# A change to a kernel

A Trainium2 kernel in raw Bass. Each change is traced through the code before it is run; then its result is given, and at the end why.

## The inputs

From the reference program:

~~~python
D_MODEL = 1024
BATCH = 1
SEQ = 512
DEPTH = 1
DEC_BATCH = 8
DEC_SEQ = 8
PAST_LEN = 1024
PAGE_SIZE = 128
HEAD_DIM = 64
N_Q_HEADS = 8
N_KV_HEADS = 2
GQA_GROUP = N_Q_HEADS // N_KV_HEADS
ATTN_WIDTH = N_Q_HEADS * HEAD_DIM
WINDOW = 128
ATTN_BLOCK = WINDOW
ROPE_THETA = 10000.0
N_GMLP_HEADS = 8
GMLP_HEAD_DIM = 64
GMLP_WIDTH = N_GMLP_HEADS * GMLP_HEAD_DIM
CHUNK = 128
MIX_WIDTH = ATTN_WIDTH + GMLP_WIDTH
Q_END = ATTN_WIDTH
K_END = Q_END + N_KV_HEADS * HEAD_DIM
V_END = K_END + N_KV_HEADS * HEAD_DIM
GU_END = V_END + GMLP_WIDTH
IN_WIDTH = GU_END + GMLP_WIDTH
N_MEM = 256
MEM_HEADS = 4
MEM_HEAD_DIM = 64
MEM_WIDTH = MEM_HEADS * MEM_HEAD_DIM
PEER_HEADS = 8
N_KEYS = 128
N_EXPERTS = N_KEYS * N_KEYS
PEER_TOPK = 16
D_KEY = 256
D_HALF = D_KEY // 2
PEER_BLOCK = 128
EPS = 1e-6
NEG_INF = -1e30
kernel_name = 'hymba_swa_sgu_peer_decode_step'
~~~

The reference program's inputs, by name, type and shape:

~~~text
x_prompt: float32 [1, 512, 1024]
x_sample: float32 [8, 8, 1024]
mem_prompt: float32 [1, 256, 1024]
cache_swa_k: float32 [1, 8, 128, 2, 64]
cache_swa_v: float32 [1, 8, 128, 2, 64]
cache_mem_k: float32 [1, 8, 256, 4, 64]
cache_mem_v: float32 [1, 8, 256, 4, 64]
g_mix: float32 [1, 1024]
w_in: float32 [1, 1024, 1792]
attn_sinks: float32 [1, 8]
g_sgu: float32 [1, 8, 64]
w_spatial: float32 [1, 8, 128, 128]
b_spatial: float32 [1, 8, 128]
g_attn_out: float32 [1, 512]
g_gmlp_out: float32 [1, 512]
w_out: float32 [1, 1024, 1024]
g_cross: float32 [1, 1024]
g_mem: float32 [1, 1024]
w_cq: float32 [1, 1024, 256]
w_mk: float32 [1, 1024, 256]
w_mv: float32 [1, 1024, 256]
w_co: float32 [1, 256, 1024]
g_ffn: float32 [1, 1024]
w_peer_q: float32 [1, 1024, 2048]
peer_sub_keys: float32 [1, 8, 2, 128, 128]
peer_u: float32 [1, 16384, 1024]
peer_v: float32 [1, 16384, 1024]
g_final: float32 [1024]
~~~

## The kernel

This version passes the check below. Parts that the changes do not touch are left out, as marked.

~~~python
from contextlib import ExitStack
import numpy as np
import concourse.bass as bass
from concourse import mybir
F32 = mybir.dt.float32
BF16 = mybir.dt.bfloat16
U32 = mybir.dt.uint32
ALU = mybir.AluOpType
ACT = mybir.ActivationFunctionType
AX_X = mybir.AxisListType.X
P = 128
D = 1024
KD = D // P
TILES = 5
NTOK = TILES * P
SAMPLES, SAMPLE_LEN = 8, 8
NS = SAMPLES * SAMPLE_LEN
PAST = 1024
HD = 64
HEADS, KV, GROUP = 8, 2, 4
NMEM = 256
MHEADS = 4
PHEADS, NKEYS, TOPK = 8, 128, 16
# ... lines 24 to 26 left out
BLOCKS = 4 + 4 * PHEADS
RING = 4
INW = 1792
def shape_tables():
# ... lines 31 to 39 left out
    gather = np.zeros((P, 2, P))
# ... lines 41 to 44 left out
    half = HD // 2
# ... lines 46 to 48 left out
    rot = np.concatenate([np.cos(ang), np.cos(ang), -np.sin(ang), np.sin(ang)], -1)
# ... lines 50 to 64 left out
def hybrid_step(nc, I, O):
    ctx = ExitStack()
    with ctx:
        def sb(name, n, dt=F32):
            return ctx.enter_context(nc.sbuf_tensor(name, [P, n], dt))
        def sem(name):
            return ctx.enter_context(nc.semaphore(name))
        x_res = sb("x_res", TILES * D)
        xT = sb("xT", KD * NTOK)
        A = sb("A", 16384)
        R = sb("R", 24960)
        ident = sb("ident", P)
        band = sb("band", 2 * P)
        eps = sb("eps", 1)
        iota = sb("iota", TOPK)
        headsel = sb("headsel", 4)
        gather = sb("gather", 2 * P)
        g_sgu = sb("g_sgu", 512)
        gains = sb("gains", 48)
        sinks = sb("sinks", HEADS)
        sinks_s = sb("sinks_s", KV)
        bias_p, bias_s = gains[:, 32:40], gains[:, 40:48]
        stat = sb("stat", 96)
        ps = ctx.enter_context(nc.psum_tensor("ps", [P, 8 * 512], F32))
        def bank(n, w=512, k=1):
            return ps[:, n * 512:n * 512 + w]
        def v3(ap, a):
            return ap.rearrange("p (a b) -> p a b", a=a)
        def xr(t):
            return x_res[:, bass.ds(t * D, D)] if not isinstance(t, int) else x_res[:, t * D:(t + 1) * D]
        xTv = v3(xT[:, :], KD)
        w_in = v3(A[:, 0:KD * INW], KD)
        rot = v3(A[:, 14336:14336 + TILES * P], TILES)
        tmp = A[:, 15872:16384]
# ... lines 99 to 122 stand in the diff
            return R[:, PB + t * INW + a:PB + t * INW + b]
        mem_x = v3(R[:, PB:PB + 2048], 2)
        mem_T = v3(R[:, PB + 2048:PB + 4096], KD)
        w_mk = v3(R[:, PB + 4096:PB + 6144], KD)
        w_mv = v3(R[:, PB + 6144:PB + 8192], KD)
        mk = v3(R[:, PB + 8192:PB + 8704], 2)
        w_cq = v3(R[:, 17152:19200], KD)
        mkT = v3(R[:, 21120:21632], 2)
        mv = v3(R[:, 21760:22272], 2)
        kT = R[:, 22272:22912]
        xs = [R[:, 22912:23936], R[:, 23936:24960]]
        kmT = R[:, 0:4096].rearrange("p (b c k) -> p b c k", b=SAMPLES, c=2)
# ... lines 135 to 139 left out
        kmem = R[:, PB:PB + 4096].rearrange("p (b c k) -> p b c k", b=SAMPLES, c=2)
        vmem = R[:, PB + 4096:PB + 8192].rearrange("p (b c k) -> p b c k", b=SAMPLES, c=2)
# ... lines 142 to 147 left out
        oT_l = v3(band[:, :], 2)
        o_l = gather[:, :]
        xn = R[:, 0:5120]
        u_ring = [R[:, 5120 + i * D:5120 + (i + 1) * D] for i in range(RING)]
        v_ring = [R[:, 9216 + i * D:9216 + (i + 1) * D] for i in range(RING)]
# ... lines 153 to 167 left out
        idx = v3(R[:, 24192:24256].bitcast(U32), 4)
# ... lines 169 to 190 left out
        ssq_f = stat[:, 80:85]
        rstd_f = stat[:, 85:90]
        ld_tab, ld_mem, ld_wmkv, ld_small = (sem(n) for n in ("ld_tab", "ld_mem", "ld_wmkv", "ld_small"))
        ld_x = [sem(f"ld_x{t}") for t in range(TILES)]
        ld_win = [sem(f"ld_win{c}") for c in range(4)]
# ... lines 196 to 202 stand in the diff
        std_ready = sem("std_ready")
        xs_ready = sem("xs_ready")
        tr_done = sem("tr_done")
        xT_ready = sem("xT_ready")
        chain_v = sem("chain_v")
        chain_a = sem("chain_a")
        mkv_done, mkv_out, mkT_done, mkT_out = (sem(n) for n in ("mkv_done", "mkv_out", "mkT_done", "mkT_out"))
        pq_done, pkv_done, pgu_done, pgv_done = (sem(n) for n in ("pq_done", "pkv_done", "pgu_done", "pgv_done"))
        q_out, kv_out, gu_out, gv_out = (sem(n) for n in ("q_out", "kv_out", "gu_out", "gv_out"))
        w_masked, wT_done, wT_out = (sem(n) for n in ("w_masked", "wT_done", "wT_out"))
# ... lines 213 to 236 left out
        u_landed = [sem(f"u_landed{i}") for i in range(RING)]
        v_landed = [sem(f"v_landed{i}") for i in range(RING)]
        u_used, v_used = sem("u_used"), sem("v_used")
        gelu_ready, coef_ready, diag_ready, acc_added = (
            sem(n) for n in ("gelu_ready", "coef_ready", "diag_ready", "acc_added"))
        apart_v, apart_p = sem("apart_v"), sem("apart_p")
        fin_std, fin_y = sem("fin_std"), sem("fin_y")
        block = ctx.enter_context(nc.Block())
        N_MIX, N_MRG, N_CRS = 2, 7, 12
        G_MIX, G_MEM, G_MRG, G_CRS = range(4)
# ... lines 247 to 254 left out
            def chain(ins):
                count(ins)
                hold()
            return chain, count, hold, state
        def run_blocks(eng, one):
# ... lines 260 to 264 left out
            for b in range(33, BLOCKS + 1):
                one(b, b % 4, b < BLOCKS, True)
# ... lines 267 to 272 left out
        def beside(b, k, step, ffn):
            if not isinstance(b, int) or b > 4:
# ... lines 275 to 281 left out
            return (b + 4) // 8, (b + 4) % 8
        @block.sync
        def _(sp):
            def load(dst, src, s):
                sp.dma_start(dst, src).then_inc(s, 16)
# ... lines 287 to 311 stand in the diff
                store(O[f"swa_{name}_s"][0, :, 0:P - SAMPLE_LEN].rearrange("b w h d -> b (w h d)"),
                      I[f"cache_swa_{name}"][0, :, SAMPLE_LEN:P].rearrange("b w h d -> b (w h d)"))
            sp.wait_ge(mkv_out, 4)
            for j in range(2):
                store(O["mem_k"][0, 0, j * P:(j + 1) * P].rearrange("m h d -> m (h d)"), mk[:, j, :])
                store(O["mem_v"][0, 0, j * P:(j + 1) * P].rearrange("m h d -> m (h d)"), mv[:, j, :])
            sp.wait_ge(pgv_done, TILES)
            sp.wait_ge(kv_out, TILES)
# ... lines 320 to 330 stand in the diff
                    store(O[f"swa_{name}_s"][0, b, P - SAMPLE_LEN:P].rearrange("w h d -> w (h d)"),
                          proj(0, a, a + P)[b * 8:(b + 1) * 8])
            sp.wait_ge(gvn_out, 1)
            store(O["sgu_v"][0].rearrange("b t h d -> (b t) (h d)"), proj(0, 1280, 1792)[0:NS])
            sp.wait_ge(sgu_out, TILES)
            sp.wait_ge(attn_out, TILES)
            load(w_pq, I["w_peer_q"][0].rearrange("(k p) n -> p k n", p=P), ld_wpq)
            sp.wait_ge(xs_ready, N_CRS)
            sp.wait_ge(stored, 16 * len(STORES))
            for b in range(SAMPLES):
                load(kmem[:, b], I["cache_mem_k"][0, b].rearrange("(c p) h d -> p c (h d)", p=P), ld_mcache)
                load(vmem[:, b], I["cache_mem_v"][0, b].rearrange("(c p) h d -> p c (h d)", p=P), ld_mcache)
            sp.wait_ge(kmT_done, 4)
            load(sk_raw, I["peer_sub_keys"][0].rearrange("h c k d -> k (h c) d"), ld_sk)
            sp.wait_ge(c_sc, 1)
            load(w_co, I["w_co"][0].rearrange("(k p) n -> p k n", p=P), ld_wco)
            sp.wait_ge(xn_ready, TILES)
            load(g_fin, I["g_final"].rearrange("(a d) -> a d", a=1).broadcast_to([P, D]), ld_fin)
            for t in range(TILES):
                sp.wait_ge(fin_y, t + 1)
                if t == 0:
                    dst, src = O["y_s"].rearrange("a b d -> (a b) d"), y_out[0][0:NS]
                else:
                    dst, src = O["y_p"][0, (t - 1) * P:t * P], y_out[t]
                sp.dma_start(dst, src).then_inc(y_stored, 16)
            sp.wait_ge(y_stored, 16 * TILES)
        @block.gpsimd
# ... lines 358 to 374 stand in the diff
                for k in range(TOPK):
                    i = k % RING
                    if u:
                        if k >= RING or not isinstance(b, int) or b > 0:
                            pool.wait_ge(u_used, b * TOPK + (k - RING + 1))
                        pool.sem_inc(apart_p, 1)
# ... lines 381 to 393 stand in the diff
        def _(act):
            chain, count, hold, _ = chain_of(act, chain_a)
            def norm(n, src, parts=((0, D),)):
                if n >= 2:
                    act.wait_ge(tr_done, n - 1)
                for j, (a, b) in enumerate(parts):
                    ins = act.activation(xs[n % 2][:, a:b], src[j], ACT.Square, accum_out=ssq[n % 2][:, j:j + 1])
                    count(ins)
                hold()
                w = len(parts)
# ... lines 404 to 434 stand in the diff
            def gating_std(t):
                act.wait_ge(gv_ssq, t + 1)
                act.activation(gv_ss, gv_ss, ACT.Sqrt, bias=eps[:, 0:1], scale=1.0 / HD).then_inc(gv_std, 1)
            def qkT_evac(t):
                act.wait_ge(qkT_done, t + 1)
                act.activation(kT[:, t * P:(t + 1) * P], bank(5)[:, 0:P], ACT.Copy).then_inc(qkT_out, 1)
                act.activation(qT, v3(bank(4), 4), ACT.Copy).then_inc(qkT_out, 1)
            gating_std(0)
            act.wait_ge(wT_done, 1)
            act.activation(wT_p, ps[:, 2048:3072].rearrange("p (h t) -> p h t", h=HEADS), ACT.Copy).then_inc(wT_out, 1)
            act.activation(wT_s, ps[:, 3072:4096].rearrange("p (h t) -> p h t", h=HEADS), ACT.Copy).then_inc(wT_out, 1)
            act.wait_ge(kcT_done, 1)
            act.activation(kcT, ps[:, 0:1024].rearrange("p (b k) -> p b k", b=SAMPLES), ACT.Copy).then_inc(kcT_out, 1)
# ... lines 448 to 455 left out
            act.activation(pTc, v3(bank(4), 4), ACT.Copy).then_inc(pT_out, 1)
            act.activation(pTn[0:NS], v3(bank(5), 4)[0:NS], ACT.Copy).then_inc(pT_out, 1)
            act.wait_ge(qTr_out, 1)
            qkT_evac(1)
            def merged_norm(t):
                act.wait_ge(attn_out, t + 1)
                act.wait_ge(sgu_out, t + 1)
                norm(N_MRG + t, [proj(t, 0, 512), proj(t, 768, 1280)], ((0, 512), (512, 1024)))
# ... lines 464 to 482 left out
            act.activation(mv_l, mv, ACT.Copy).then_inc(mv_moved, 1)
            for c in range(2):
                act.wait_ge(qc_done, c + 1)
                act.activation(qcT[:, c, :], bank(2 * c)[:, 0:P], ACT.Copy).then_inc(qc_out, 1)
            for c in range(2):
                act.activation(qcT_l[:, 4 * c:4 * c + 3, :], v3(bank(2 * c)[:, P:512], 3), ACT.Copy)\
                   .then_inc(qc_out, 1)
                act.activation(qcT_l[:, 4 * c + 3, :], bank(2 * c + 1)[:, 0:P], ACT.Copy).then_inc(qc_out, 1)
            for g in range(4):
                act.wait_ge(kmT_done, g + 1)
                act.activation(kmT[:, 2 * g:2 * g + 2], ps[:, (4 + 2 * (g % 2)) * 512:(6 + 2 * (g % 2)) * 512]
                               .rearrange("p (b c k) -> p b c k", b=2, c=2), ACT.Copy).then_inc(kmT_out, 1)
# ... lines 495 to 499 left out
            act.activation(pT_c[:, 0:4, :], v3(bank(2), 4), ACT.Copy).then_inc(c_pTo, 1)
            act.wait_ge(c_oT, 1)
            act.activation(oT_c, v3(bank(5)[:, 0:256], 2), ACT.Copy).then_inc(c_oTo, 1)
            act.wait_ge(skT_done, 1)
            act.activation(v3(skT, 4), v3(ps[:, 0:2048], 4), ACT.Copy).then_inc(skT_out, 1)
# ... lines 505 to 516 left out
            def cross(t, step):
# ... lines 518 to 525 left out
                elif step < 4:
                    act.wait_ge(l_pT, 2 * n + step - 1)
                    act.activation(pT_l[:, 4 * step - 8:4 * step - 4, :], v3(bank(7), 4), ACT.Copy).then_inc(l_pTo, 1)
                elif step == 5:
                    act.wait_ge(l_oT, n + 1)
                    act.activation(oT_l, v3(bank(7)[:, 0:256], 2), ACT.Copy).then_inc(l_oTo, 1)
# ... lines 532 to 534 left out
            def copy_xT(s):
                t = 0 if isinstance(s, int) and s < 4 else tile_head(s)[0]
                act.wait_ge(pq_q, s - 1) if not isinstance(s, int) or s > 1 else None
                if isinstance(t, int):
                    act.wait_ge(f_out, 2 * t + 2)
                src = xTv[:, :, t * P:(t + 1) * P] if isinstance(t, int) else xTv[:, :, bass.ds(t * P, P)]
                act.activation(xT_cur[cur(s)], src, ACT.Copy).then_inc(xTcur_ready, 1)
            cur_m = [0]
            def cur(s):
                return (s if isinstance(s, int) else cur_m[0]) % 2
            def queries_out(s, w):
                act.wait_ge(pq_q, s + 1)
                act.activation(q_sb[:, 0:w], bank(4)[:, 0:w], ACT.Copy).then_inc(pq_qo, 1)
            def queriesT_out(s, w):
                act.wait_ge(pq_t, s + 1)
                act.activation(qT_sb[:, 0:w // P, :], v3(bank(5)[:, 0:w], w // P), ACT.Copy).then_inc(pq_to, 1)
            def scores_out(s):
                act.wait_ge(pq_s, s + 1)
                if not isinstance(s, int) or s > 0:
                    act.wait_ge(best_ready, s)
                act.activation(ss, v3(bank(6)[:, 0:256], 2), ACT.Copy).then_inc(pq_so, 1)
            def gates(s, m):
                act.wait_ge(best_ready, s + 1)
                act.activation(gate[:, m, :], bestv, ACT.Exp, bias=negtop, accum_out=esum).then_inc(gexp_ready, 1)
            def copy_x(b):
                t = 0 if isinstance(b, int) and b < 4 else tile_head(b)[0]
                if not isinstance(b, int) or b > 1:
                    act.wait_ge(u_used, b * TOPK - TOPK)
                if isinstance(t, int):
# ... lines 564 to 577 stand in the diff
                    if k >= RING or not isinstance(b, int) or b > 1:
                        act.wait_ge(v_used, b * TOPK + (k - RING + 1 - TOPK))
                    act.activation(diag[:, k % RING, :], base, ACT.Copy,
                                   scale=coef[:, diag_m[0], k:k + 1]).then_inc(diag_ready, 1)
            diag_m = [0]
# ... lines 583 to 592 stand in the diff
                if v:
                    act.wait_ge(coef_ready, b)
                    diagonals(b, 0, 2)
                for k in range(TOPK):
                    if v and k + 2 < TOPK:
                        diagonals(b, k + 2, k + 3)
                    if more and k == 1:
# ... lines 600 to 605 stand in the diff
                        final(b - 33)
                    beside(b, k, cross, ffn)
                if u:
                    act.wait_ge(u_used, b * TOPK + TOPK)
                    act.activation(hgelu[:, m % 2, :], hdot[:, m % 2, :], ACT.Gelu).then_inc(gelu_ready, 1)
                if more:
                    gates(b + 2, (m + 2) % 4)
            def final(t):
                act.wait_ge(acc_added, 8 * t + 4)
                act.wait_ge(xcur_ready, 8 * t + 4)
                chain(act.activation(y_out[t], xr(t), ACT.Square, accum_out=stat[:, 64 + t:65 + t]))
                act.activation(stat[:, 64 + t:65 + t], stat[:, 64 + t:65 + t], ACT.Sqrt, bias=eps[:, 0:1],
# ... lines 618 to 621 left out
        def _(dve):
            chain, _, _, steps = chain_of(dve, chain_v)
            def scale_rows(n, src, parts=((0, D),)):
                w = len(parts)
                dve.wait_ge(std_ready, n + 1)
                if n >= 2:
                    dve.wait_ge(tr_done, n - 1)
                chain(dve.reciprocal(rstd[n % 2][:, 0:w], ssq[n % 2][:, 0:w]))
                for j, (a, b) in enumerate(parts):
                    ins = dve.tensor_scalar(xs[n % 2][:, a:b], src[j], rstd[n % 2][:, j:j + 1], None, ALU.mult)
                ins.then_inc(xs_ready, 1)
            def take_T(n, dst, g):
                dve.wait_ge(tr_done, n + 1)
                q = norm_bank(n)
                for j in range(2):
                    ins = dve.tensor_tensor(
                        dst[:, 4 * j:4 * j + 4], v3(bank(q + j), 4),
                        gains[:, g * KD + 4 * j:g * KD + 4 * j + 4].unsqueeze(2).broadcast_to([P, 4, P]), ALU.mult)
# ... lines 640 to 655 stand in the diff
                t3 = tmp[:, 0:n * HD].rearrange("p (h d) -> p h d", d=HD)
                half = HD // 2
                def ang(a, b):
                    return rot[:, t, a:b].unsqueeze(1).broadcast_to([P, n, b - a])
                dve.tensor_tensor(t3[:, :, 0:half], r3[:, :, half:HD], ang(HD, HD + half), ALU.mult)
                dve.tensor_tensor(t3[:, :, half:HD], r3[:, :, 0:half], ang(HD + half, 2 * HD), ALU.mult)
                ang_c = rot[:, t, 0:HD]
                if n == HEADS:
                    o = dst.rearrange("p (a j d) -> p j a d", j=2, d=HD)
                    for j in range(2):
                        ins = dve.tensor_tensor(o[:, j], r3[:, 4 * j:4 * j + 4],
                                                ang_c.unsqueeze(1).broadcast_to([P, 4, HD]), ALU.mult)
                    chain(ins)
                    for j in range(2):
                        ins = dve.tensor_tensor(o[:, j], o[:, j], t3[:, 4 * j:4 * j + 4], ALU.add)
                else:
                    o = dst.rearrange("p (h d) -> p h d", d=HD)
                    chain(dve.tensor_tensor(o, r3, ang_c.unsqueeze(1).broadcast_to([P, n, HD]), ALU.mult))
                    ins = dve.tensor_tensor(o, o, t3, ALU.add)
                return ins
            def mix_rows(t):
                dve.wait_ge(ld_x[t], 32 if t == 0 else 16)
                scale_rows(N_MIX + t, [xr(t)])
            mix_rows(0)
            take_T(N_MIX, tile_T(0), G_MIX)
            mix_rows(1)
            dve.wait_ge(ld_rot, 16)
            for t in range(TILES):
                if t + 1 < TILES:
                    take_T(N_MIX + t + 1, tile_T(t + 1), G_MIX)
                if t + 2 < TILES:
# ... lines 687 to 693 stand in the diff
                dve.wait_ge(q_out, t + 1)
                dve.wait_ge(pkv_done, t + 1)
                chain(dve.tensor_copy(proj(t, 640, 768), bank(1)[:, P:2 * P]))
# ... lines 697 to 702 stand in the diff
                dve.wait_ge(gv_out, t + 1)
                if t >= 2:
                    dve.wait_ge(sgu_out, t - 1)
                chain(dve.tensor_tensor(t3, gv, gv, ALU.mult))
                dve.tensor_reduce(gv_ss, t3, AX_X, ALU.add).then_inc(gv_ssq, 1)
            def gating_values(t):
# ... lines 709 to 711 left out
                chain(dve.tensor_tensor(gv, gv, gv_r.unsqueeze(2).broadcast_to([P, HEADS, HD]), ALU.mult))
                dve.tensor_tensor(proj(t, 1280, 1792), proj(t, 1280, 1792), g_sgu[:, :], ALU.mult).then_inc(gvn_out, 1)
            def gated(t):
                dve.wait_ge(mixed_done, t + 1)
                if t > 0:
                    dve.wait_ge(gv_ssq, min(t + 2, TILES))
                bias = bias_s if t == 0 else bias_p
                chain(dve.tensor_tensor(t3, v3(bank(6 if t == 0 else 5), HEADS),
                                        bias.unsqueeze(2).broadcast_to([P, HEADS, HD]), ALU.add))
                dve.wait_ge(gu_out, t + 1)
# ... lines 722 to 734 stand in the diff
                                      qT[:, :, bg * 32:(bg + 1) * 32].rearrange("p h (b i) -> p b h i", b=4))
            ins.then_inc(qTr_out, 1)
            gated(0)
            dve.wait_ge(sgu_out, 1)
            dve.wait_ge(sc_done, 1)
            dve.wait_ge(ld_swa, 48)
            for j in range(4):
                ins = dve.scalar_tensor_tensor(s_smp[:, j, :], bank(j // 2)[:, (j % 2) * 192:(j % 2) * 192 + 192],
                                               0.125, smask[:, j % 2, :], ALU.mult, ALU.add)
            chain(ins)
            chain(dve.tensor_reduce(mx[:, 0:4], s_smp, AX_X, ALU.max))
            for kv in range(KV):
                ins = dve.tensor_tensor(mx[:, 2 * kv:2 * kv + 2], mx[:, 2 * kv:2 * kv + 2],
                                        sinks_s[:, kv:kv + 1].broadcast_to([P, 2]), ALU.max)
            chain(ins)
            chain(dve.tensor_scalar(nmx[:, 0:4], mx[:, 0:4], -1.0, None, ALU.mult))
            for kv in range(KV):
                ins = dve.tensor_tensor(es[:, 2 * kv:2 * kv + 2], nmx[:, 2 * kv:2 * kv + 2],
                                        sinks_s[:, kv:kv + 1].broadcast_to([P, 2]), ALU.add)
# ... lines 754 to 756 left out
            chain(dve.tensor_tensor(rs[:, 0:4], rs[:, 0:4], es[:, 0:4], ALU.add))
# ... lines 758 to 760 left out
            for j in range(4):
                for h in range(4):
                    ins = dve.tensor_scalar(o_exp[:, j, h * HD:(h + 1) * HD], bank(2)[:, j * HD:(j + 1) * HD],
                                            rden[:, j:j + 1], headsel[:, h:h + 1], ALU.mult, ALU.mult)
# ... lines 765 to 768 left out
            def add_out(n, q, done, out):
                dve.wait_ge(done, n + 1)
                dve.tensor_tensor(xr(n), xr(n), ps[:, q * 512:(q + 2) * 512], ALU.add).then_inc(out, 1)
# ... lines 772 to 775 left out
            for t in range(1, TILES):
# ... lines 777 to 789 left out
                dve.tensor_tensor(es, nmx, sinks[:, :], ALU.add).then_inc(sc_max, 1)
# ... lines 791 to 826 left out
            dve.tensor_scalar(nmx[:, 0:2], mx[:, 0:2], -0.125, None, ALU.mult).then_inc(c_max, 1)
# ... lines 828 to 839 left out
            def ffn(t, part):
                if part == 1:
                    dve.wait_ge(f_std, t + 1)
                    chain(dve.reciprocal(rstd_f[:, t:t + 1], ssq_f[:, t:t + 1]))
                    dve.scalar_tensor_tensor(xn[:, t * D:(t + 1) * D], xr(t), rstd_f[:, t:t + 1], g_ffn,
                                             ALU.mult, ALU.mult).then_inc(xn_ready, 1)
            def cross(t, step):
                n = t - 1
                if step < 2:
# ... lines 849 to 853 left out
                    dve.tensor_scalar(nmx[:, w], mx[:, w], -0.125, None, ALU.mult).then_inc(l_max, 1)
# ... lines 855 to 864 left out
                elif step >= 6:
# ... lines 866 to 868 left out
                    dve.tensor_tensor(part, part, bank(7), ALU.add).then_inc(l_add, 1)
# ... lines 870 to 872 left out
            def apart():
                dve.sem_inc(apart_v, 1)
# ... lines 875 to 888 left out
            def best_pairs(s):
# ... lines 890 to 895 left out
                dve.tensor_scalar(negtop, bestv[:, 0:1], -1.0, None, ALU.mult).then_inc(best_ready, 1)
            def experts_of(s, m):
# ... lines 898 to 909 left out
                if not isinstance(s, int) or s >= 4:
                    dve.wait_ge(v_landed[3], 64 * (s - 3))
                dve.scalar_tensor_tensor(idx[:, m, :], chosen[:, 0, :], float(NKEYS), chosen[:, 1, :],
                                         ALU.mult, ALU.add).then_inc(idx_ready, 1)
# ... lines 914 to 922 left out
            def add_acc(b, m):
                s = b - 2
                dve.wait_ge(v_used, s * TOPK + TOPK)
# ... lines 926 to 933 left out
            def one(b, m, u, v):
                more = u and not (isinstance(b, int) and b + 2 >= BLOCKS)
                if u:
                    dve.wait_ge(xcur_ready, b + 1)
                    for k in range(TOPK):
                        dve.wait_ge(u_landed[k % RING], b * 64 + 16 * (k // RING + 1))
                        dve.tensor_tensor_reduce(u_ring[k % RING], u_ring[k % RING], xn_cur[m % 2], 1.0, 0.0, ALU.mult,
                                                 ALU.add, hdot[:, m % 2, k:k + 1]).then_inc(u_used, 1)
# ... lines 942 to 967 left out
            def final(t):
# ... lines 969 to 972 left out
                dve.scalar_tensor_tensor(y_out[t], xr(t), c, g_fin, ALU.mult, ALU.mult).then_inc(fin_y, 1)
# ... lines 974 to 982 left out
            for b in range(33, BLOCKS + 1):
                one(b, b % 4, b < BLOCKS, True)
            dve.wait_ge(acc_added, BLOCKS - 1)
            add_acc(BLOCKS + 1, (BLOCKS + 1) % 4)
            final(TILES - 1)
        @block.tensor
        def _(pe):
            def transposes(n):
                pe.wait_ge(xs_ready, n + 1)
                if n >= 2:
                    pe.wait_ge(xT_ready, n - 1)
                q = norm_bank(n)
                for k in range(KD):
                    ins = pe.transpose(bank(q + k // 4)[:, (k % 4) * P:(k % 4 + 1) * P],
                                       xs[n % 2][:, k * P:(k + 1) * P], ident[:, :])
                ins.then_inc(tr_done, 1)
            def product(out, lhs, rhs, n=KD):
# ... lines 1000 to 1032 stand in the diff
                            lambda k: w_in[:, k, a:b]).then_inc(done, 1)
            pe.wait_ge(w_masked, 1)
            for n, w in enumerate((wsp, w_smp)):
                for h in range(HEADS):
                    ins = pe.transpose(ps[:, 2048 + n * 1024 + h * P:2048 + n * 1024 + (h + 1) * P], w[:, h, :],
                                       ident[:, :])
            ins.then_inc(wT_done, 1)
# ... lines 1040 to 1042 left out
            for b in range(SAMPLES):
                ins = pe.transpose(ps[:, b * P:(b + 1) * P], kc[:, b, :], ident[:, :])
            ins.then_inc(kcT_done, 1)
            def heads_T(t):
                for a in range(4):
                    pe.transpose(bank(4)[:, a * P:(a + 1) * P], proj(t, a * P, (a + 1) * P), ident[:, :])
                pe.transpose(bank(5)[:, 0:P], proj(t, 512, 640), ident[:, :]).then_inc(qkT_done, 1)
            pe.wait_ge(wT_out, 2)
            heads_T(0)
            def gating(t, out):
                pe.wait_ge(gvn_out, t + 1)
                for h in range(HEADS):
# ... lines 1055 to 1060 left out
            for j in range(4):
                kv, bg = j // 2, j % 2
                rows = slice(64 * kv, 64 * kv + 64)
                o = bank(j // 2)[:, (j % 2) * 192:(j % 2) * 192 + 192]
                ins = pe.matmul(o[:, P:P + NS], qTr[rows, bg, :], kT[rows, 0:NS], start=True, stop=True)
# ... lines 1066 to 1078 left out
            for j in range(4):
                kv, bg = j // 2, j % 2
# ... lines 1081 to 1101 left out
            for t in range(1, TILES):
# ... lines 1103 to 1105 left out
                for h in range(HEADS):
                    rows = slice(64 * (h // 4), 64 * (h // 4) + 64)
# ... lines 1108 to 1129 left out
                for h in range(HEADS):
                    kv = h // 4
# ... lines 1132 to 1146 left out
            pe.wait_ge(ld_wc, 16)
# ... lines 1148 to 1213 left out
            def cross(t, step):
                n = t - 1
                if step < 2:
# ... lines 1217 to 1222 left out
                    rows = slice(64 * step, 64 * step + 64)
# ... lines 1224 to 1298 left out
            def experts(b, m, k0, k1):
# ... lines 1300 to 1302 left out
                for k in range(k0, k1):
                    pe.wait_ge(diag_ready, b * TOPK + (k + 1 - TOPK))
                    pe.wait_ge(v_landed[k % RING], b * 64 + 16 * (k // RING + 1) - 64)
# ... lines 1306 to 1308 left out
                    ins.then_inc(v_used, 1)
            def one(b, m, u, v):
                more = u and not (isinstance(b, int) and b + 2 >= BLOCKS)
# ... lines 1312 to 1330 left out
def kernel(**inputs):
# ... lines 1332 to 1334 left out
    arrays, I, O = {}, {}, {}
    for name in _INS:
        a = np.ascontiguousarray(inputs[name])
        arrays[f"in_{name}"] = a
        I[name] = nc.dram_tensor(f"in_{name}", a.shape, F32, kind="ExternalInput").ap()
    for name, a in shape_tables().items():
        arrays[f"tab_{name}"] = a
        I["tab_" + name] = nc.dram_tensor(f"tab_{name}", a.shape, F32, kind="ExternalInput").ap()
    for name, shape in _OUTS.items():
        O[name] = nc.dram_tensor(f"out_{name}", shape, F32, kind="ExternalOutput").ap()
# ... lines 1345 to 1347 left out
~~~

## The check

Each version is built for the chip and then run in the instruction-level simulator with its race detector on. The run must end, and the outputs must be finite and agree with the reference within bounds. A version can fail by a data race, a semaphore race, a deadlock, NaN or inf, wrong values, a read of memory that it has not written, or a refusal by the build. The simulator fills memory that was never written with NaN and refuses most reads of bytes that still belong to an earlier tile.

## Change 1, to the kernel above

~~~diff
--- before.py
+++ after.py
@@ -99,24 +99,24 @@
         rows48 = A[0:48, 15000:15128]
         s_sb = v3(A[:, 0:2048], HEADS)
         pT = v3(A[:, 2048:4096], 16)
-        w_smp = v3(A[:, 2048:3072], HEADS)
         qT = v3(A[:, 4096:4608], 4)
-        wsp = v3(A[:, 5120:6144], HEADS)
         wT_p = v3(A[:, 6144:7168], HEADS)
         wT_s = v3(A[:, 7168:8192], HEADS)
         kc = v3(A[:, 8192:9216], SAMPLES)
         vc = v3(A[:, 9216:10240], SAMPLES)
         kcT = v3(A[:, 10240:11264], SAMPLES)
         smask = v3(A[:, 11264:11648], 2)
-        blocks = A[:, 11648:11776]
-        tril = A[:, 11776:11904]
-        w8 = v3(A[:, 12288:12352], HEADS)
         qTr = v3(A[:, 12352:12608], 2)
         s_smp = v3(A[:, 12608:13376], 4)
         pTc = v3(A[:, 13376:13888], 4)
         pTn = v3(A[:, 13888:14400], 4)
         o_exp = v3(A[:, 14400:15424], 4)
         w_pq = v3(A[:, :], KD)
+        wsp = v3(R[:, 17152:18176], HEADS)
+        w_smp = v3(R[:, 18176:19200], HEADS)
+        tril = R[:, 20608:20736]
+        blocks = R[:, 20736:20864]
+        w8 = v3(R[:, 20864:20928], HEADS)
         w_out = v3(R[:, 0:8192], KD)
         PB = 8192
         def proj(t, a, b):
@@ -196,7 +196,7 @@
         ld_wout, ld_wc, ld_swa, ld_gating, ld_mcache, ld_wpq, ld_sk, ld_ffn, ld_fin = (
             sem(n) for n in ("ld_wout", "ld_wc", "ld_swa", "ld_gating", "ld_mcache", "ld_wpq", "ld_sk",
                              "ld_ffn", "ld_fin"))
-        ld_rot = sem("ld_rot")
+        ld_rot, ld_late = sem("ld_rot"), sem("ld_late")
         ld_rows, gT_done, gT_out = sem("ld_rows"), sem("gT_done"), sem("gT_out")
         stored = sem("stored")
         y_stored = sem("y_stored")
@@ -287,25 +287,37 @@
             def store(dst, src):
                 STORES.append(1)
                 sp.dma_start(dst, src).then_inc(stored, 16)
+            load(ident[:, :], I["tab_ident"][:, :], ld_tab)
+            load(eps[:, :], I["tab_eps"][:, :], ld_tab)
             load(mem_x, I["mem_prompt"][0].rearrange("(t p) d -> p t d", p=P), ld_mem)
-            for name, dst in (("ident", ident), ("eps", eps), ("band", band), ("iota", iota),
-                              ("headsel", headsel), ("gather", gather)):
-                load(dst[:, :], I["tab_" + name][:, :], ld_tab)
+            for row, name in ((8 * G_MIX, "g_mix"), (8 * G_MEM, "g_mem"), (8 * G_MRG, "g_attn_out"),
+                              (8 * G_MRG + 4, "g_gmlp_out"), (8 * G_CRS, "g_cross")):
+                src = I[name][0].rearrange("(k p) -> k p", p=P)
+                load(rows48[row:row + src.shape[0]], src, ld_rows)
+            load(rows48[32:40], I["b_spatial"][0], ld_rows)
+            load(rows48[40:48].rearrange("h (c t) -> h c t", t=8),
+                 I["b_spatial"][0, :, 0:8].unsqueeze(1).broadcast_to([HEADS, 16, 8]), ld_rows)
             load(w_mk, I["w_mk"][0].rearrange("(k p) n -> p k n", p=P), ld_wmkv)
             load(w_mv, I["w_mv"][0].rearrange("(k p) n -> p k n", p=P), ld_wmkv)
-            load(rot, v3(I["tab_rot"][:, :], TILES), ld_rot)
-            for t in range(TILES):
-                if t == 0:
-                    flat = I["x_sample"].rearrange("a b d -> (a b) d")
-                    load(xr(0)[0:NS], flat, ld_x[0])
-                    load(xr(0)[NS:P], flat, ld_x[0])
-                else:
-                    load(xr(t), I["x_prompt"][0, (t - 1) * P:t * P, :], ld_x[t])
+            flat = I["x_sample"].rearrange("a b d -> (a b) d")
+            load(xr(0)[0:NS], flat, ld_x[0])
+            load(xr(0)[NS:P], flat, ld_x[0])
             win = I["w_in"][0].rearrange("(k p) n -> p k n", p=P)
             for c, (a, b) in enumerate(((0, 512), (512, 768), (768, 1280), (1280, 1792))):
                 load(w_in[:, :, a:b], win[:, :, a:b], ld_win[c])
+                if c == 0:
+                    load(xr(1), I["x_prompt"][0, 0:P, :], ld_x[1])
+                    load(rot, v3(I["tab_rot"][:, :], TILES), ld_rot)
+            for t in range(2, TILES):
+                load(xr(t), I["x_prompt"][0, (t - 1) * P:t * P, :], ld_x[t])
+            for name, dst in (("band", band), ("iota", iota), ("headsel", headsel), ("gather", gather)):
+                load(dst[:, :], I["tab_" + name][:, :], ld_late)
+            load(wsp, I["w_spatial"][0].rearrange("h t r -> t h r"), ld_gating)
+            load(tril, I["tab_tril"][:, :], ld_gating)
+            load(blocks, I["tab_blocks"][:, :], ld_gating)
+            for c in range(2 * SAMPLES):
+                load(w8[c * 8:(c + 1) * 8], I["w_spatial"][0, :, 0:8, 0:8].rearrange("h t r -> t h r"), ld_gating)
             load(w_out, I["w_out"][0].rearrange("(k p) n -> p k n", p=P), ld_wout)
-            load(w_cq, I["w_cq"][0].rearrange("(k p) n -> p k n", p=P), ld_wc)
             load(g_ffn, I["g_ffn"][0:1, :].broadcast_to([P, D]), ld_ffn)
             load(fold, I["tab_fold"][:, :], ld_ffn)
             for name in ("k", "v"):
@@ -320,11 +332,8 @@
             load(kc, I["cache_swa_k"][0].rearrange("b w h d -> w b (h d)"), ld_swa)
             load(vc, I["cache_swa_v"][0].rearrange("b w h d -> w b (h d)"), ld_swa)
             load(smask, v3(I["tab_smask"][:, :], 2), ld_swa)
-            load(wsp, I["w_spatial"][0].rearrange("h t r -> t h r"), ld_gating)
-            load(tril, I["tab_tril"][:, :], ld_gating)
-            load(blocks, I["tab_blocks"][:, :], ld_gating)
-            for c in range(2 * SAMPLES):
-                load(w8[c * 8:(c + 1) * 8], I["w_spatial"][0, :, 0:8, 0:8].rearrange("h t r -> t h r"), ld_gating)
+            sp.wait_ge(wT_done, 1)
+            load(w_cq, I["w_cq"][0].rearrange("(k p) n -> p k n", p=P), ld_wc)
             for name, a in (("k", 512), ("v", 640)):
                 store(O[f"swa_{name}_p"][0, 0].rearrange("w h d -> w (h d)"), proj(TILES - 1, a, a + P))
                 for b in range(SAMPLES):
@@ -358,17 +367,17 @@
         def _(pool):
             def small(dst, src):
                 pool.dma_start(dst, src).then_inc(ld_small, 16)
-            for r, name in ((8 * G_MIX, "g_mix"), (8 * G_MEM, "g_mem"), (8 * G_MRG, "g_attn_out"),
-                            (8 * G_MRG + 4, "g_gmlp_out"), (8 * G_CRS, "g_cross")):
-                src = I[name][0].rearrange("(k p) -> k p", p=P)
-                pool.dma_start(rows48[r:r + src.shape[0]], src).then_inc(ld_rows, 16)
-            pool.dma_start(rows48[32:40], I["b_spatial"][0]).then_inc(ld_rows, 16)
-            pool.dma_start(rows48[40:48].rearrange("h (c t) -> h c t", t=8),
-                           I["b_spatial"][0, :, 0:8].unsqueeze(1).broadcast_to([HEADS, 16, 8])).then_inc(ld_rows, 16)
             small(g_sgu[:, :], I["g_sgu"].rearrange("a h d -> a (h d)").broadcast_to([P, 512]))
             small(sinks[:, :], I["attn_sinks"][0:1, :].broadcast_to([P, HEADS]))
             pool.wait_ge(x1_out, TILES)
             pool.memset(q_bd, 0.0).then_inc(qbd_zero, 1)
+            def gather_v(b, m, k):
+                if k >= RING or not isinstance(b, int) or b > 1:
+                    pool.wait_ge(v_used, b * TOPK + (k - RING + 1 - TOPK))
+                pool.sem_inc(apart_p, 1)
+                pool.indirect_dma_start(
+                    v_ring[k % RING], None, I["peer_v"][0],
+                    bass.IndirectOffsetOnAxis(ap=idx[:, (m + 3) % 4, k:k + 1], axis=0)).then_inc(v_landed[k % RING], 16)
             def gathers(b, m, u, v):
                 if u:
                     pool.wait_ge(idx_ready, b + 1)
@@ -381,13 +390,11 @@
                         pool.indirect_dma_start(
                             u_ring[i], None, I["peer_u"][0],
                             bass.IndirectOffsetOnAxis(ap=idx[:, m, k:k + 1], axis=0)).then_inc(u_landed[i], 16)
-                    if v:
-                        if k >= RING or not isinstance(b, int) or b > 1:
-                            pool.wait_ge(v_used, b * TOPK + (k - RING + 1 - TOPK))
-                        pool.sem_inc(apart_p, 1)
-                        pool.indirect_dma_start(
-                            v_ring[i], None, I["peer_v"][0],
-                            bass.IndirectOffsetOnAxis(ap=idx[:, (m + 3) % 4, k:k + 1], axis=0)).then_inc(v_landed[i], 16)
+                    if v and not (isinstance(b, int) and b == 1 and k < RING):
+                        gather_v(b, m, k)
+                    if isinstance(b, int) and b == 0 and k == RING - 1:
+                        for first in range(RING):
+                            gather_v(1, 1, first)
             pool.wait_ge(skT_out, 1)
             run_blocks(pool, gathers)
         @block.scalar
@@ -404,31 +411,33 @@
                 act.activation(ssq[n % 2][:, 0:w], ssq[n % 2][:, 0:w], ACT.Sqrt, bias=eps[:, 0:1],
                                scale=1.0 / (parts[0][1] - parts[0][0])).then_inc(std_ready, 1)
             act.wait_ge(ld_mem, 16)
-            act.wait_ge(ld_tab, 16 * 6)
+            act.wait_ge(ld_tab, 32)
             for j in range(2):
                 norm(j, [mem_x[:, j, :]])
-                if j == 0:
-                    act.wait_ge(gT_done, 1)
-                    act.activation(gains[:, :], bank(3)[:, 0:48], ACT.Copy).then_inc(gT_out, 1)
-            for j in range(2):
+            act.wait_ge(gT_done, 1)
+            act.activation(gains[:, :], bank(3)[:, 0:48], ACT.Copy).then_inc(gT_out, 1)
+            def mix_norm(t):
+                act.wait_ge(ld_x[t], 32 if t == 0 else 16)
+                norm(N_MIX + t, [xr(t)])
+            def mem_out(j):
                 act.wait_ge(mkv_done, j + 1)
                 act.activation(mk[:, j, :], bank(j)[:, 0:256], ACT.Copy).then_inc(mkv_out, 1)
                 act.activation(mv[:, j, :], bank(j)[:, 256:512], ACT.Copy).then_inc(mkv_out, 1)
             def proj_out(t):
                 act.wait_ge(pgu_done, t + 1)
-                if t == 0:
+                if t == TILES - 1:
                     act.wait_ge(stored, 16 * 6)
                 act.activation(proj(t, 768, 1280), bank(2), ACT.Gelu).then_inc(gu_out, 1)
                 act.wait_ge(pgv_done, t + 1)
                 act.activation(proj(t, 1280, 1792), bank(3), ACT.Gelu).then_inc(gv_out, 1)
-            def mix_norm(t):
-                act.wait_ge(ld_x[t], 32 if t == 0 else 16)
-                norm(N_MIX + t, [xr(t)])
             mix_norm(0)
-            act.wait_ge(mkT_done, 1)
-            act.activation(mkT[:, :, :], v3(bank(2), 2), ACT.Copy).then_inc(mkT_out, 1)
+            mem_out(0)
             mix_norm(1)
+            mem_out(1)
             for t in range(TILES):
+                if t == 0:
+                    act.wait_ge(mkT_done, 1)
+                    act.activation(mkT[:, :, :], v3(bank(3), 2), ACT.Copy).then_inc(mkT_out, 1)
                 if t + 2 < TILES:
                     mix_norm(t + 2)
                 proj_out(t)
@@ -564,14 +573,17 @@
                     act.wait_ge(xn_ready, t + 1)
                 src = xn[:, t * D:(t + 1) * D] if isinstance(t, int) else xn[:, bass.ds(t * D, D)]
                 act.activation(xn_cur[cur(b)], src, ACT.Copy).then_inc(xcur_ready, 1)
+            copy_xT(0)
+            copy_x(0)
+            copy_xT(1)
             for s in range(2):
-                copy_xT(s)
                 queries_out(s, 512)
                 queriesT_out(s, 512)
                 scores_out(s)
-                gates(s, s)
                 if s == 0:
-                    copy_x(0)
+                    gates(s, s)
+            copy_xT(2)
+            copy_x(1)
             def diagonals(b, k0, k1):
                 base = fold if isinstance(b, int) and b <= 4 else ident[:, :]
                 for k in range(k0, k1):
@@ -583,10 +595,11 @@
             def one(b, m, u, v):
                 more = u and not (isinstance(b, int) and b + 2 >= BLOCKS)
                 w = 512 if isinstance(b, int) and b + 2 < 4 else 256
-                if more:
+                first = isinstance(b, int) and b == 0
+                if more and not first:
                     cur_m[0] = m + 2
                     copy_xT(b + 2)
-                if u and not (isinstance(b, int) and b + 1 >= BLOCKS):
+                if u and not first and not (isinstance(b, int) and b + 1 >= BLOCKS):
                     cur_m[0] = m + 1
                     copy_x(b + 1)
                 diag_m[0] = (m + 1) % 2
@@ -600,6 +613,8 @@
                         queries_out(b + 2, w)
                     if more and k == 3:
                         queriesT_out(b + 2, w)
+                        if first:
+                            gates(1, 1)
                     if more and k == 5:
                         scores_out(b + 2)
                     if k == 9 and isinstance(b, int) and b >= 33:
@@ -640,16 +655,27 @@
                 ins.then_inc(xT_ready, 1)
             def tile_T(t):
                 return xTv[:, :, t * P:(t + 1) * P]
+            def sample_sinks():
+                dve.wait_ge(ld_small, 32)
+                dve.wait_ge(ld_late, 64)
+                for kv in range(KV):
+                    ins = dve.tensor_tensor(tmp[:, kv * 4:kv * 4 + 4], sinks[:, kv * 4:kv * 4 + 4], headsel[:, :],
+                                            ALU.mult)
+                chain(ins)
+                chain(dve.tensor_reduce(sinks_s[:, :], v3(tmp[:, 0:8], 2), AX_X, ALU.add))
+            def mask_gating():
+                dve.wait_ge(ld_gating, 16 * 19)
+                dve.tensor_tensor(wsp, wsp, tril.unsqueeze(1).broadcast_to([P, HEADS, P]), ALU.mult)
+                for h in range(HEADS):
+                    ins = dve.tensor_tensor(w_smp[:, h, :].rearrange("p (b r) -> p b r", b=16),
+                                            blocks.rearrange("p (b r) -> p b r", b=16),
+                                            w8[:, h, :].unsqueeze(1).broadcast_to([P, 16, 8]), ALU.mult)
+                ins.then_inc(w_masked, 1)
             dve.wait_ge(ld_mem, 16)
-            dve.wait_ge(ld_small, 32)
-            dve.wait_ge(ld_tab, 16 * 6)
-            for kv in range(KV):
-                ins = dve.tensor_tensor(tmp[:, kv * 4:kv * 4 + 4], sinks[:, kv * 4:kv * 4 + 4], headsel[:, :], ALU.mult)
-            chain(ins)
-            chain(dve.tensor_reduce(sinks_s[:, :], v3(tmp[:, 0:8], 2), AX_X, ALU.add))
+            for j in range(2):
+                scale_rows(j, [mem_x[:, j, :]])
             dve.wait_ge(gT_out, 1)
             for j in range(2):
-                scale_rows(j, [mem_x[:, j, :]])
                 take_T(j, mem_T[:, :, j * P:(j + 1) * P], G_MEM)
             def rope(src, dst, t, n):
                 r3 = src.rearrange("p (h d) -> p h d", d=HD)
@@ -687,7 +713,6 @@
                     mix_rows(t + 2)
                 dve.wait_ge(pq_done, t + 1)
                 if t == 0:
-                    dve.wait_ge(mkT_done, 1)
                     dve.wait_ge(mkv_done, 2)
                 ins = rope(bank(0), proj(t, 0, 512), t, HEADS)
                 ins.then_inc(q_out, 1)
@@ -697,6 +722,10 @@
                 ins = rope(bank(1)[:, 0:P], proj(t, 512, 640), t, KV)
                 ins.then_inc(kv_out, 1)
                 dve.wait_ge(kv_out, t + 1)
+                if t == 1:
+                    sample_sinks()
+                if t == 2:
+                    mask_gating()
             t3 = tmp.rearrange("p (h d) -> p h d", d=HD)
             def gating_squares(t):
                 gv = proj(t, 1280, 1792).rearrange("p (h d) -> p h d", d=HD)
@@ -722,13 +751,6 @@
                 dve.tensor_tensor(proj(t, 768, 1280), proj(t, 768, 1280), tmp, ALU.mult).then_inc(sgu_out, 1)
             gating_squares(0)
             gating_values(0)
-            dve.wait_ge(ld_gating, 16 * 19)
-            dve.tensor_tensor(wsp, wsp, tril.unsqueeze(1).broadcast_to([P, HEADS, P]), ALU.mult)
-            for h in range(HEADS):
-                ins = dve.tensor_tensor(w_smp[:, h, :].rearrange("p (b r) -> p b r", b=16),
-                                        blocks.rearrange("p (b r) -> p b r", b=16),
-                                        w8[:, h, :].unsqueeze(1).broadcast_to([P, 16, 8]), ALU.mult)
-            ins.then_inc(w_masked, 1)
             dve.wait_ge(qkT_out, 2)
             for bg in range(2):
                 ins = dve.tensor_copy(qTr[:, bg, :].rearrange("p (b h i) -> p b h i", b=4, h=4),
@@ -1000,33 +1022,37 @@
                 for k in range(n):
                     ins = pe.matmul(out, lhs(k), rhs(k), start=(k == 0), stop=(k == n - 1))
                 return ins
-            pe.wait_ge(ld_tab, 16 * 6)
+            pe.wait_ge(ld_tab, 32)
             pe.wait_ge(ld_rows, 16 * 7)
             pe.transpose(bank(3)[:, 0:48], rows48, ident[0:48, 0:48]).then_inc(gT_done, 1)
+            transposes(0)
+            transposes(1)
             for j in range(2):
-                transposes(j)
                 pe.wait_ge(xT_ready, j + 1)
                 if j == 0:
                     pe.wait_ge(ld_wmkv, 32)
                 product(bank(j)[:, 0:256], lambda k: mem_T[:, k, j * P:(j + 1) * P], lambda k: w_mk[:, k, :])
-                product(bank(j)[:, 256:512], lambda k: mem_T[:, k, j * P:(j + 1) * P], lambda k: w_mv[:, k, :]).then_inc(mkv_done, 1)
-            transposes(N_MIX)
+                product(bank(j)[:, 256:512], lambda k: mem_T[:, k, j * P:(j + 1) * P], lambda k: w_mv[:, k, :])\
+                    .then_inc(mkv_done, 1)
+                transposes(N_MIX + j)
             for t in range(TILES):
-                if t == 0:
-                    pe.wait_ge(mkv_out, 4)
-                    for c in range(2):
-                        for j in range(2):
-                            ins = pe.transpose(bank(2)[:, c * 256 + j * P:c * 256 + (j + 1) * P],
-                                               mk[:, j, c * P:(c + 1) * P], ident[:, :])
-                    ins.then_inc(mkT_done, 1)
-                    pe.wait_ge(mkT_out, 1)
-                if t + 1 < TILES:
+                if 1 < t + 1 < TILES:
                     transposes(N_MIX + t + 1)
                 pe.wait_ge(xT_ready, N_MIX + t + 1)
                 for c, (a, b, done, out) in enumerate(((0, 512, pq_done, q_out), (512, 768, pkv_done, kv_out),
                                                        (768, 1280, pgu_done, gu_out), (1280, 1792, pgv_done, gv_out))):
                     if t == 0:
                         pe.wait_ge(ld_win[c], 16)
+                        if c == 0:
+                            pe.wait_ge(mkv_out, 4)
+                        if c == 2:
+                            for half in range(2):
+                                for j in range(2):
+                                    ins = pe.transpose(bank(3)[:, half * 256 + j * P:half * 256 + (j + 1) * P],
+                                                       mk[:, j, half * P:(half + 1) * P], ident[:, :])
+                            ins.then_inc(mkT_done, 1)
+                        if c == 3:
+                            pe.wait_ge(mkT_out, 1)
                     else:
                         pe.wait_ge(out, t)
                     product(bank(c)[:, 0:b - a], lambda k: xTv[:, k, t * P:(t + 1) * P],
~~~

### Trace

1. Hunks, in order.
- Views: `wsp`, `w_smp`, `tril`, `blocks`, `w8` move from A to R[17152:19200] and R[20608:20928].
- New semaphore `ld_late`.
- SP loads: `ld_tab` counts two loads; seven `rows48` loads move to SP; gating loads come early; `w_cq` waits for `wT_done`.
- Pool: `rows48` loads leave; `gather_v` is split out, with block 1's first four issued during block 0.
- ACT start: `gT_out`, `mem_out` and `mkT` (bank 2 to 3) are reordered; the `stored` wait moves from tile 0 to tile 4.
- ACT expert prelude: `copy_xT`, `copy_x` and `gates(1, 1)` are reordered.
- DVE: `sample_sinks` at t=1, `mask_gating` at t=2; the `mkT_done` wait is removed.
- PE: transposes reordered, `mkT` inside tile 0.

2. Do the new views overlap live data? `proj(4, ...)` ends at 8192+5*1792 = 17152, where `wsp` begins. `w_smp` ends at 19200, and `w8` ends at 20928, below `mkT` at 21120. `w_cq` shares 17152:19200, but SP has `sp.wait_ge(wT_done, 1)` before its load, and `wT_done` follows both DVE masking and the PE reads. The names in lines 135 to 139, 142 to 147 and 153 to 167 are left out, so another view in 20608:20928 cannot be excluded; nothing printed collides.

3. Load counts. `ld_tab` gets `ident` and `eps`: 32, as ACT and PE wait. `ld_rows` gets 5+1+1 = 7 loads: 112, as PE waits. `ld_gating` gets 1+1+1+16 = 19, matching `16 * 19`. `ld_late` gets four: 64, waited by DVE in `sample_sinks`. `band`, `headsel` and `iota` have printed or expected DVE readers after that wait; other readers are in omitted lines.

4. Does the early pipeline deadlock? ACT runs norms 0 and 1, then `gT_out`, then norm 2 (`tr_done` 1), `mem_out(0)`, norm 3 (`tr_done` 2), `mem_out(1)`. PE runs gT, transposes 0 and 1, product 0 after `xT_ready` 1, transposes 2 (`xs_ready` 3), product 1, transposes 3. DVE scales 0 and 1, waits for `gT_out`, takes 0 and 1, scales 2, takes 2, scales 3. Each wait has its producer earlier. At t=0 PE skips `transposes` because `1 < t + 1` is false; tile 1 was already done as n=3. At t=1 it does n=4, at t=3 n=6, and at t=4 none. No cycle.

5. Is bank 3 safe? gT writes it; ACT copies it and raises `gT_out`; DVE waits for that before `take_T(0)`; PE waits for `xT_ready` before the products. PE then writes mkT at c=2, and c=3 waits for `mkT_out`. ACT waits `mkT_done` before norm 4, and PE reaches c=2 of t=0 without needing norm 4. Bank 0 and bank 1 are covered by `mkv_out` 4. The question closes on those waits.

6. Does the masking on DVE race? At t=1, `sample_sinks` writes tmp[0:8] after `kv_out` 2, so rope has finished with tmp, and both its steps are chained. At t=2 `mask_gating` writes only R. PE's weight transposes into banks 4 to 7 come after its t=4 wait `xT_ready` 7, so all `take_T` reads are over even though `w_masked` now fires early.

7. Does moving `act.wait_ge(stored, 16 * 6)` to t=4 still protect the bytes? `mk` is R[16384:16896]; `proj(4, ...)` starts at 15360, so mk covers columns 1024 to 1536, written by the two Gelu evacuations of tile 4. Tiles 0 to 3 end at 15360. DVE's tile-4 columns end at 16128. As a place for the wait it covers the bytes.

8. Does the count 96 still identify those six stores? SP issues two cache stores and four memory stores, 96 in all. Later stores also do `.then_inc(stored, 16)`. Before them SP waits `pgv_done` 5, `kv_out` 5 and `wT_done` 1. In the old code the ACT wait stood at t=0, and PE's tile 1 needed `gu_out` 1 from behind it, so `pgv_done` 5 proved that ACT had passed.

9. Now take ACT just before the `stored` wait of tile 4, with proj_out(3) done. PE at t=4 needs `pe.wait_ge(out, t)`, that is `gu_out` 4 and `gv_out` 4: met. It issues `pgu_done` 5 and `pgv_done` 5. DVE reaches `kv_out` 5 from `pq_done`, `q_out` and `pkv_done`, with nothing from ACT's tile 4. `w_masked` was raised at t=2, so PE may also finish `wT_done`, writing banks 4 to 7. The three SP waits are met, and SP issues `store(O[f"swa_{name}_p"]...)`.

10. So the seventh store can add to `stored` while ACT has not passed `>= 96`. With one of the six unfinished, for instance 80 plus 16 from store seven, the wait could pass and Gelu could overwrite `mk` under its store. The Trainium skill's DMA page states that completion is not FIFO per issuing engine, and that DMAs sharing a semaphore let later completions fill an earlier wait. In the old order `w_masked` came after `gating_squares(0)` and `gating_values(0)`; its early signal removes even a dependence on later ACT work. Nothing printed closes this.

11. Is the Pool change safe? At b=0, k=3, `gather_v(1, 1, first)` reads `idx[:, 0]`, ready by `idx_ready` 1. Slots 0 to 3 are first uses, after `skT_out`. At b=1 the loop skips k<4; k=4 waits `v_used` 1, and k=15 waits 12. `v_landed` counts are unchanged.

12. ACT prelude: `copy_xT(2)` waits `pq_q` 1, so xT_cur[0] has been read; `copy_x(1)` fills the other xn_cur. `gates(1, 1)` now follows `queriesT_out(2)` at k=3, before `scores_out(2)` needs `best_ready` 2. Whether DVE needs `gexp_ready` 2 earlier stands in omitted lines.

13. The forecast rests on step 10: one counter is met by two sets of increments, with no order between the late stores and ACT's tile-4 wait. Timing makes the six stores likely to finish long before, so finite correct values are plausible; an order-based detector should object to the semaphore first. Overlaps behind omitted lines rank below it.

Verdict before the run: it fails with a semaphore race (chance of passing: 27 in 100).

### Result

The version failed with a semaphore race.

~~~text
SemaphoreRace: SP (I-115) increments semaphore 127:stored from 96 to 112 and is not ordered after Activation (I-2438)'s wait for it >= 96, which can be met by SP (I-101) (incremented it to 16), SP (I-102) (incremented it to 32), SP (I-104) (incremented it to 48), SP (I-105) (incremented it to 64), SP (I-106) (incremented it to 80), SP (I-107) (incremented it to 96) and also by SP (I-102) (incremented it to 32), SP (I-104) (incremented it to 48), SP (I-105) (incremented it to 64), SP (I-106) (incremented it to 80), SP (I-107) (incremented it to 96) and this update: on hardware the wait may pass after either.
~~~

## Trying a fix

Steps 9 and 10 found this: I-115 is the seventh store, raising `stored` from 96 to 112 unordered after I-2438, ACT's tile-4 wait. SP can first see proof that ACT passed it; `gu_out` at `TILES` gives that and keeps the late wait.

~~~diff
--- before.py
+++ after.py
@@ -335,4 +335,5 @@
             sp.wait_ge(wT_done, 1)
             load(w_cq, I["w_cq"][0].rearrange("(k p) n -> p k n", p=P), ld_wc)
+            sp.wait_ge(gu_out, TILES)
             for name, a in (("k", 512), ("v", 640)):
                 store(O[f"swa_{name}_p"][0, 0].rearrange("w h d -> w (h d)"), proj(TILES - 1, a, a + P))
~~~

The fifth `gu_out` comes from the Gelu behind ACT's wait for 96, so every later increment of `stored` is ordered after that wait. No cycle arises: that Gelu needs only the six earlier stores and `pgu_done` 5, neither behind the new SP wait. The remaining risk is a second fault behind omitted lines, such as a view in R[20608:20928] or the DVE side of the moved `gates(1, 1)`. Chance of passing: 83 in 100.

The patched version passed the check.

The run confirms that the added SP wait closes the race without a deadlock and that no second fault shows; the patched version was not run on a chip. The patch cures the fault. It gives up issuing the late stores before ACT's fifth `gu_out`. The forecast's "only the six earlier stores and `pgu_done` 5" omits ACT's earlier program, which is also satisfied without SP's later work. An untested alternative is `sp.wait_ge(stored, 16 * 6)` at the same place, ordering the late stores after the counted ones.

## Why change 1 failed

An increment that a `>=` wait does not count, and that could help meet it in place of one that it counts, must be ordered after the wait, or after the increments that the wait does count. The rule follows from what the DMA page of the Trainium skill says of shared semaphores. Before the change PE's tile 1 needed `gu_out` 1, which ACT raised only after its wait at tile 0. A chip could be harmed: the tile-4 Gelu outputs cover all of `mk`, perhaps under its store.

The trace in hindsight. The forecast before the run was right, by the right cause. Steps 8 to 10 decided it: the count of six stores, the lack of any dependence of SP's three waits on ACT's tile-4 wait, and the example in step 10. The passing run of the patched version settles for the simulator the doubts of steps 2, 3 and 12, which rested on left-out lines: views in R[20608:20928], readers behind `ld_late`, and `gexp_ready`. The patch leaves those lines unchanged. Step 5 also depends on the unprinted `norm_bank`.

To carry over. When a wait on a shared semaphore moves, check that each increment that the wait does not count is still ordered after the wait or after the increments that the wait counts.
